# A change to a kernel

A Trainium2 kernel in raw Bass. Each change is traced through the code before it is run; then its result is given, and at the end why.

## The inputs

From the reference program:

~~~python
D_MODEL = 1024
BATCH = 1
SEQ = 256
DEPTH = 4
GRID_W = 64
CTX_LEN = 256
N_MIXERS = 3
N_A = (DEPTH + 2) // 3
N_B = (DEPTH + 1) // 3
N_C = DEPTH // 3
D_FF = 2816
FFN_CONV = 3
A_HEADS = 16
A_KV_HEADS = 4
A_HEAD_DIM = 64
A_WINDOW = 128
A_BLOCK = 128
ROPE_BASE = 10000.0
B_HEADS = 8
B_HEAD_DIM = 128
B_CONV = 3
B_CHUNK = 64
C_HEADS = 4
C_KEY_DIM = 128
C_VAL_DIM = 256
C_GATE_RANK = 16
C_GATE_TAU = 16.0
C_CHUNK = 64
NORM_EPS = 1e-5
DN_ALPHA = (2 * DEPTH) ** 0.25
DN_BETA = (8 * DEPTH) ** -0.25
kernel_name = 'hybrid_interleaved_swa_gdn_gla_prefix_dit'
~~~

The reference program's inputs, by name, type and shape:

~~~text
x: float32 [1, 256, 1024]
c: float32 [1, 1024]
ctx: float32 [1, 256, 1024]
c_ctx: float32 [1024]
ada_w: float32 [4, 1024, 6144]
ada_b: float32 [4, 6144]
ln_g: float32 [4, 2, 1024]
ln_b: float32 [4, 2, 1024]
ffn_w_up: float32 [4, 1024, 5632]
ffn_conv_w: float32 [4, 3, 2816]
ffn_conv_b: float32 [4, 2816]
ffn_w_down: float32 [4, 2816, 1024]
attn_w_qkv: float32 [2, 1024, 1536]
attn_sink: float32 [2, 16]
attn_w_o: float32 [2, 1024, 1024]
gdn_w_in: float32 [1, 1024, 4128]
gdn_conv_w: float32 [1, 3, 3072]
gdn_a_log: float32 [1, 2, 8]
gdn_dt_bias: float32 [1, 2, 8]
gdn_norm_w: float32 [1, 128]
gdn_w_o: float32 [1, 1024, 1024]
gla_w_in: float32 [1, 1024, 3104]
gla_w_gate2: float32 [1, 2, 16, 512]
gla_gate_b: float32 [1, 2, 512]
gla_norm_w: float32 [1, 256]
gla_w_o: float32 [1, 1024, 1024]
~~~

## The kernel

This version passes the check below. Parts that the changes do not touch are left out, as marked.

~~~python
from contextlib import ExitStack, contextmanager
import numpy as np
import concourse.bass as bass
from concourse import mybir
ALU = mybir.AluOpType
ACT = mybir.ActivationFunctionType
AX = mybir.AxisListType
F32 = mybir.dt.float32
F32R = mybir.dt.float32r
U8 = mybir.dt.uint8
P = 128
D = 1024
KT = D // P
# ... lines 14 to 17 left out
DEPTH = 4
# ... lines 19 to 23 left out
MOD = 6 * KT
UNIT = KT * 256
PIECE = UNIT // 4
ADA_N = 512
ADA_BLOCKS = 6 * D // ADA_N
# ... lines 29 to 34 stand in the diff
A_SCALE = A_HD ** -0.5
GRID_W = 64
B_HEADS, B_HD = 8, 128
B_TAIL = 4 * B_HEADS
C_HEADS, C_KD, C_VD, C_RANK, C_TAU = 4, 128, 256, 16, 16.0
# ... lines 40 to 42 left out
NL = len(LEVELS)
# ... lines 44 to 99 left out
class Engine:
    def __init__(self, eng, own, gate):
        self.eng, self.own, self.gate = eng, own, gate
        self.at, self.turn = {}, None
    def skip(self, sem, n=1):
        k = sem.name
        self.at[k] = self.at.get(k, 0) + n
    def next(self, sem, n=1):
        self.skip(sem, n)
        v = self.at[sem.name]
        return v if self.turn is None else v + self.turn[0] * self.turn[1][sem.name]
    def step(self):
        self.skip(self.own)
        return 1
    def count(self):
        return self.next(self.own, 0)
    def stand(self):
        if self.turn is not None:
            self.eng.sem_inc(self.gate, 1)
# ... lines 119 to 121 left out
        before = dict(self.at)
# ... lines 123 to 130 left out
def build(nc, a, out):
    with ExitStack() as ctx:
        top = [nc.sbuf_base + (-nc.sbuf_base) % 64]
        def sb(name, shape, dt=F32, at=None):
            size = int(np.prod(shape[1:])) * (1 if dt == U8 else 4)
            if at is None:
                at = top[0]
                top[0] += (size + 63) // 64 * 64
            assert at + size <= nc.sbuf_usable_end, (name, at + size)
            return nc.alloc_sbuf_tensor_at(name, shape, dt, offset=at)
        sem = lambda n: ctx.enter_context(nc.semaphore(n))
        banks = ctx.enter_context(nc.psum_tensor("bank", [P, 8, 512], F32))
        bank = [banks[:, i, :] for i in range(8)]
        con = sb("con", [P, K_N])
        msk = sb("msk", [P, 2 * NL + 1, P], U8)
        vec = sb("vec", [P, ROWT * P])
        mod = sb("mod", [P, DEPTH, MOD, 2])
        aff = sb("aff", [P, DEPTH, 4, KT, 2])
# ... lines 149 to 151 left out
        w_raw = sb("w_raw", [P, 2, UNIT])
        w_hi = sb("w_hi", [P, 4, PIECE], F32R)
        w_lo = sb("w_lo", [P, 4, PIECE], F32R)
        arow = sb("arow", [P, ADA_N])
        U0 = top[0]
        u_hi = sb("u_hi", [P, KT, TOK], F32R)
# ... lines 158 to 164 stand in the diff
        top[0] += TOK * 4
        sink = sb("sink", [P, 2, A_HEADS])
        nsink = sb("nsink", [P, 2, A_HEADS])
# ... lines 168 to 172 left out
        AR0 = top[0]
        K4 = 2048
# ... lines 175 to 180 stand in the diff
        gs_lo = sb("gs_lo", [P, 4, TOK], F32R, at=AR0 + (FT + 4) * K4)
        cv = sb("cv", [P, 2, TOK], at=AR0 + (FT + 8) * K4)
        sT_kept = sb("sT_kept", [P, KT, 30], at=AR0 + (FT + 10) * K4)
        aq = sb("aq", [P, KT, TOK], at=AR0)
        ak = sb("ak", [P, 2, TOK], at=AR0 + 8 * K4)
        akd = sb("akd", [P, A_KV, TOK], at=AR0 + 10 * K4)
        av = sb("av", [P, TT, 256], at=AR0 + 14 * K4)
        ap_ = sb("ap", [P, 3, 2, TOK], at=AR0 + 16 * K4)
        apt = sb("apt", [P, 3, 2, TOK], at=AR0 + 22 * K4)
        art = sb("art", [P, 2, SEQ], at=AR0 + 28 * K4)
        ast = sb("ast", [P, 5, 4, 2], at=AR0 + 29 * K4)
        bq = sb("bq", [P, B_HEADS, TOK], at=AR0)
        bk = sb("bk", [P, B_HEADS, TOK], at=AR0 + 8 * K4)
        bv = sb("bv", [P, TT, B_HEADS, P], at=AR0 + 16 * K4)
        bo = sb("bo", [P, B_HEADS, TOK], at=AR0 + 24 * K4)
# ... lines 196 to 198 left out
        bsq = sb("bsq", [P, 2, TOK], at=LN0 + 2 * K4)
        H2 = 2 * B_HEADS
        B0 = LN0 + 4 * K4
# ... lines 202 to 204 left out
        btz = sb("tail_z", [B_TAIL, TOK], at=LN0 + 6 * K4)
        bt = [[sb(f"b{n}{d}", [P, 4, P], at=U0 + (3 + 6 * d + i) * K4) for i, n in enumerate(("D", "E", "AT", "NL", "TT", "A"))]
              for d in range(2)]
        bT = sb("bT", [P, 4, P], at=U0 + 15 * K4)
        Z0, E0 = AR0, AR0 + 32 * K4
# ... lines 210 to 213 left out
        zN = [sb(f"zN{d}", [P, ZF], at=Z0 + (2 + 2 * d) * K4) for d in range(2)]
        ztmp = sb("ztmp", [P, 2, 512], at=Z0 + 6 * K4)
        zT = [sb(f"zT{d}", [P, ZF], at=E0 + 2 * d * K4) for d in range(2)]
        kkc = sb("kkc", [P, 32, 32], at=E0 + 4 * K4)
        bT32 = [sb("bT320", [P, 32, 32], at=E0 + 4 * K4), sb("bT321", [P, 32, 32], at=E0)]
        bTT32 = [sb("bTT320", [P, 32, 32], at=U0 + K4), sb("bTT321", [P, 32, 32], at=U0 - K4)]
        C_STAGES = C_HEADS * (NL + 2)
        SCAN = {}
        for first, d, hp in ((20, 0, 0), (C_STAGES + 2, 0, 1), (C_STAGES + 20, 1, 0)):
            for st in range(TT):
                SCAN[first + 4 * st] = (d, hp, st)
        state_bank = lambda d, hp, st: (6, 4)[st % 2] if (d, hp) == (1, 1) else 6
        PROJ = [4, 5, 6, 7, 8, 9, 10, 11, 12, 13, 14, 15, 0, 1, 2, 3]
        cq = sb("cq", [P, C_HEADS, TOK], at=AR0)
        ck = sb("ck", [P, C_HEADS, TOK], at=AR0 + 4 * K4)
        cvt = sb("cvt", [P, TT, C_HEADS * C_VD], at=AR0 + 8 * K4)
        cla = sb("cla", [P, TT, 2 * C_K], at=AR0 + 16 * K4)
        cAT = sb("cAT", [P, C_HEADS, TOK], at=AR0 + 24 * K4)
        ckl = sb("ckl", [P, C_HEADS, TT, P], at=AR0 + 28 * K4)
        cqe = sb("cqe", [P, C_HEADS, TOK], at=U0)
        cqf = sb("cqf", [P, 3, TOK], at=E0)
        ckf = sb("ckf", [P, 3, TOK], at=E0 + 3 * K4)
        co = sb("co", [P, KT, TOK], at=U0 + 8 * K4)
        cg = sb("cg", [P, KT, TOK], at=ADA0)
        cS = sb("cS", [P, C_HEADS, C_VD], at=LN0)
        cF = sb("cF", [P, 3, TOK], at=U0 + 4 * K4)
        cb = sb("cb", [P, 2, TOK], at=LN0 + 4 * K4)
        clow = sb("clow", [33, TOK], at=LN0)
        cw2 = sb("cw2", [33, 2 * C_K], at=LN0 + K4)
        clg = sb("clg", [P, 4, TOK], at=LN0 + 3 * K4)
        ctw = sb("ctw", [P, KT, C_TAIL], at=LN0 + 6 * K4)
# ... lines 245 to 250 stand in the diff
        w_done = sem("piece_multiplied")
        ada_loaded = [sem("ada_loaded_0"), sem("ada_loaded_1")]
        ada_0_loaded = [sem(f"ada_0_loaded_{i}") for i in range(ADA_SLOTS)]
        ada_done = sem("ada_multiplied")
        ada_copied = sem("ada_rows_copied")
        ada_turned = sem("ada_columns_ready")
# ... lines 257 to 259 left out
        mod_ready = sem("modulation_ready")
# ... lines 261 to 264 left out
        xt_copied = sem("x_copied")
# ... lines 266 to 273 left out
        xh_ready = sem("normed_ready")
# ... lines 275 to 362 left out
        own = {e: sem(f"{e}_step") for e in ("sp", "act", "pe", "dve", "pool")}
# ... lines 364 to 380 left out
        KIND = ["attn", "gdn", "gla", "attn"]
# ... lines 382 to 384 left out
        toks = lambda l: slice(CTX if last(l) else 0, TOK)
        seqs = lambda l: (1,) if last(l) else (0, 1)
        half = lambda s: slice(s * CTX, s * CTX + 256)
# ... lines 388 to 391 left out
        column = lambda W, c: W[:, c:c + 256].rearrange("(k p) n -> p k n", p=P)
        k4 = lambda t: t.rearrange("p (k n) -> p k n", k=4)
        ada_half = lambda l, h, c: a["ada_w"][l][h * 512:(h + 1) * 512, c].rearrange("(k p) n -> p k n", p=P)
        block = ctx.enter_context(nc.Block())
        @block.sync
        def _(eng):
            sp = Engine(eng, own["sp"], gates["sp"])
            unit = [0]
            def load(src, ks=KT, shared=False):
                s = unit[0] % 2
                if unit[0] >= 2:
                    eng.wait_ge(w_split, sp.next(w_split, 3 if shared else 4))
                    sp.stand()
                    if shared:
                        eng.wait_ge(w_fourth, sp.next(w_fourth))
                        sp.stand()
                dst = w_raw[:, s, :].rearrange("p (k n) -> p k n", k=ks)
                eng.dma_start(dst, src).then_inc(w_loaded[s], 16)
                unit[0] += 1
            def load_ada(n):
                if n >= ADA_FIRST + 2:
                    eng.wait_ge(ada_done, sp.next(ada_done))
                src = ada_half(0, n % 2, slice(n // 2 * ADA_N, (n // 2 + 1) * ADA_N))
                eng.dma_start(k4(ada_w[:, n % 2, :]), src).then_inc(ada_loaded[n % 2], 16)
            eng.dma_start(con[:], a["consts"]).then_inc(s_con, 16)
            eng.dma_start(sink[:].rearrange("p a b -> p (a b)"),
# ... lines 418 to 424 stand in the diff
            cw = rowv(a["ffn_conv_w"], "l k (r p) -> (l k r) p")
            small += [(3, 0, cw[0:128]), (4, 0, cw[128:256]), (5, 0, cw[256:264]), (5, 8, rowv(a["ffn_conv_b"], "l (r p) -> (l r) p")),
                      (5, 96, rowv(a["c_ctx"], "(r p) -> r p")), (5, 104, rowv(a["c"], "b (r p) -> (b r) p")),
                      (6, 0, rowv(a["gdn_conv_w"][0], "k (r p) -> (k r) p")), (6, 72, a["gdn_norm_w"]),
                      (6, 73, rowv(a["gla_norm_w"], "a (r p) -> (a r) p"))]
            for t, r0, src in small:
                eng.dma_start(rows[r0:r0 + src.shape[0], t, :], src).then_inc(s_con, 16)
# ... lines 432 to 447 stand in the diff
                    eng.wait_ge(ada_done, sp.next(ada_done, ADA_SLOTS))
                    load_ada(ADA_FIRST)
                    load_ada(ADA_FIRST + 1)
                    for n in range(2):
                        load(column(wo, n * 256))
                    for n in range(ADA_FIRST + 2, ADA_UNITS):
                        load_ada(n)
                if KIND[l] == "gdn":
                    w = a["gdn_w_in"][0]
                    for n in PROJ[:2]:
                        load(column(w, n * 256))
# ... lines 459 to 461 left out
                    for n in PROJ[2:]:
                        load(column(w, n * 256))
                    wo = a["gdn_w_o"][slot]
                if KIND[l] == "gla":
                    w = a["gla_w_in"][0]
                    for n in range(2):
                        load(column(w, n * 256))
# ... lines 469 to 473 left out
                    for n in (2, 3, 8, 9, 10, 11, 4, 5, 6, 7):
                        load(column(w, n * 256))
                    wo = a["gla_w_o"][slot]
                for n in range(2 if l == 0 else 0, 4):
                    load(column(wo, n * 256))
# ... lines 479 to 482 left out
                if S:
                    for i in range(2):
                        load(column(up, i * 256 + D_FF))
                        load(column(up, i * 256), shared=(i == 1))
                with sp.loop(FT // 2 - (2 if S else 0), per) as i:
                    load(gate_half(bass.ds(i * 256 + (512 if S else 0) + D_FF, 256)), shared=S)
                    load(gate_half(bass.ds(i * 256 + (512 if S else 0), 256)), shared=S)
                down = a["ffn_w_down"][l]
                down_rows = lambda r: down[r, :].rearrange("(f p) n -> p f n", p=P)
                load(down_rows(slice(0, 256)), 2, S)
                with sp.loop(4, per) as i:
                    load(down_rows(bass.ds(i * 512 + 256, 256)), 2, S)
                    load(down_rows(bass.ds(i * 512 + 512, 256)), 2, S)
                load(down_rows(slice(9 * 256, 10 * 256)), 2, S)
                load(down_rows(slice(10 * 256, 11 * 256)), 2, S)
# ... lines 498 to 502 left out
        def _(eng):
            pool = Engine(eng, own["pool"], gates["pool"])
            unit = [0]
            def split(n=1, pieces=4):
                for _ in range(n):
# ... lines 508 to 510 left out
                    for q in range(pieces):
# ... lines 512 to 514 left out
                        src = w_raw[:, s, q * PIECE:(q + 1) * PIECE]
                        eng.tensor_scalar(w_hi[:, q, :], src, 1.0, 0.0, ALU.mult, ALU.add).then_inc(pool.own, pool.step())
                        eng.wait_ge(pool.own, pool.count())
                        pool.stand()
                        eng.tensor_tensor(w_lo[:, q, :], src, w_hi[:, q, :].bitcast(F32), ALU.subtract).then_inc(w_split, 1)
                    pool.skip(w_done, 4 - pieces)
                    unit[0] += 1
            def new_x(l, w):
                for t in range(KT):
                    eng.wait_ge(uhi_ready, pool.next(uhi_ready))
                    T = toks(l)
                    eng.tensor_scalar(x[:, t, T], x[:, t, T], vec[:, LNG(l, w, t):LNG(l, w, t) + 1],
                                      vec[:, LNB(l, w, t):LNB(l, w, t) + 1], ALU.mult, ALU.add).then_inc(x_ready, 1)
# ... lines 528 to 553 left out
            def linear_attention():
                pool.skip(od_ready, 16)
                for d in range(2):
                    for n in range(C_HEADS * (NL + 2)):
                        N = d * C_STAGES + n
# ... lines 559 to 602 left out
        @block.scalar
        def _(eng):
            act = Engine(eng, own["act"], gates["act"])
# ... lines 606 to 611 stand in the diff
                        eng.wait_ge(u_ready, act.next(u_ready))
                    eng.wait_ge(xh_ready, act.next(xh_ready))
                    for s in seqs(l):
                        eng.activation(u32[:, t % 2, half(s)], x[:, t, half(s)], ACT.Identity,
                                                bias=aff[:, l_aff, 2 * w + 1, t, s:s + 1],
                                                scale=aff[:, l_aff, 2 * w, t, s:s + 1]).then_inc(act.own, act.step())
                    eng.wait_ge(act.own, act.count())
                    eng.activation(u_hi[:, t, S], u32[:, t % 2, S], ACT.Copy).then_inc(uhi_ready, 1)
                    if ada_layer is not None and t in (2, 3):
                        eng.wait_ge(ada_done, act.next(ada_done))
                        load_ada(ada_layer, t - 2, 2 * ADA_N)
            first_u = [0]
            def attention(l):
                slot, T = l // 3, toks(l)
                qts = range(T.start // P, TT)
                for n in range(5):
                    eng.wait_ge(w_done, act.next(w_done, 4))
                    for m in range(2):
                        b = bank[(n % 2) * 2 + m]
                        dst, S = (aq[:, 2 * n + m, T], T) if n < 4 else (ak[:, m, :], slice(0, TOK))
# ... lines 632 to 668 left out
            def delta_net():
# ... lines 670 to 724 left out
                for s in range(TT):
                    for hg in range(2):
                        first = (s, hg) == (0, 0)
# ... lines 728 to 764 left out
            def linear_attention():
# ... lines 766 to 794 left out
                for d in range(2):
                    for n in range(C_HEADS * (NL + 2)):
                        h, v = divmod(n, NL + 2)
                        N = d * C_STAGES + n
# ... lines 799 to 819 left out
                        if step and step[0] == 0:
                            _, hp, st = step
                            tk = slice(st * P, (st + 1) * P)
# ... lines 823 to 841 left out
            def load_ada(l, slot, c):
                eng.dma_start(k4(ada_w[:, slot, :]), ada_half(l, slot, bass.ds(c, ADA_N))).then_inc(ada_loaded[slot], 16)
# ... lines 844 to 846 left out
            def norm_stats(l, w, ada_layer=None):
                S = toks(l)
                strips = slice(S.start // P * 32, P)
# ... lines 850 to 852 left out
                for t in range(KT):
                    if ada_layer is not None and t in (0, 3):
                        eng.wait_ge(ada_done, act.next(ada_done))
                        load_ada(ada_layer, t // 3, ADA_N)
# ... lines 857 to 861 left out
                eng.wait_ge(var_ready, act.next(var_ready))
                eng.activation(srow[strips, :], bank[STAT[w][1]][strips, 0:P], ACT.Sqrt, bias=con[strips, K_COL:K_COL + 1]).then_inc(std_ready, 1)
            eng.wait_ge(vec_ready, act.next(vec_ready, ROWT))
# ... lines 865 to 871 stand in the diff
                if KIND[l] == "attn":
                    attention(l)
                if KIND[l] == "gdn":
# ... lines 875 to 888 left out
                if l == 0:
                    eng.wait_ge(mod_ready, act.next(mod_ready))
                make_u(l, 1, l, l + 1 if more else None)
                def up_pair(i, load):
# ... lines 893 to 901 left out
                    if load:
                        eng.wait_ge(ada_done, act.next(ada_done))
                        act.stand()
                        load_ada(l + 1, 0, i * ADA_N + 3 * ADA_N)
# ... lines 906 to 909 left out
                    if load:
                        eng.wait_ge(ada_done, act.next(ada_done))
                        act.stand()
                        load_ada(l + 1, 1, i * ADA_N + 3 * ADA_N)
# ... lines 914 to 939 left out
                if l + 1 < LAYERS:
                    eng.wait_ge(mod_ready, act.next(mod_ready))
                    make_u(l + 1, 0, l)
        @block.tensor
        def _(eng):
# ... lines 945 to 952 left out
            def column_unit(hi, lo, banks, T, first=None, shared=False):
                for q in range(4):
                    piece(q, shared)
                    for k in (2 * q, 2 * q + 1):
                        if first:
                            first(k)
# ... lines 959 to 964 left out
            def tile_unit(hi, lo, banks, T, between):
                for m in range(2):
# ... lines 967 to 974 left out
                    if m == 1:
                        eng.wait_ge(tile_done, pe.next(tile_done, 2))
                        eng.sem_inc(w_done, 4)
# ... lines 978 to 988 left out
            def attention(l):
                slot, T = l // 3, toks(l)
                qts = range(T.start // P, TT)
                def rotate(t, src):
                    if t >= 2:
                        eng.wait_ge(rot_used, pe.next(rot_used))
# ... lines 995 to 1001 stand in the diff
                            rotate(m, aq[:, m, CTX:])
                for m in (8, 9):
# ... lines 1004 to 1010 left out
                for i in range(len(pairs) + 4):
# ... lines 1012 to 1048 left out
                    if l == 0 and i >= 2 and i % 4 in (2, 3) and (i - 2) // 4 < ADA_BLOCKS - ADA_FIRST // 2:
                        if i == 2:
                            eng.wait_ge(mod_ready, pe.next(mod_ready))
                        elif i % 4 == 2:
                            eng.wait_ge(ada_added, pe.next(ada_added))
                        ada_unit(i % 2, ada_w, i % 2, ada_loaded[i % 2])
                    if l == 0 and i >= 5 and i % 4 == 1:
                        ada_turn(0, 7)
# ... lines 1057 to 1061 left out
            def head_finish(heads):
# ... lines 1063 to 1069 left out
                eng.sem_inc(ss_ready, 1)
# ... lines 1071 to 1075 left out
            def o_tile(heads):
                def first(k):
# ... lines 1078 to 1080 left out
                return first
# ... lines 1082 to 1191 left out
            def delta_net():
# ... lines 1193 to 1237 left out
                for s in range(TT):
                    for hg in range(2):
                        first = (s, hg) == (0, 0)
# ... lines 1241 to 1338 left out
            def ada_unit(h, ring, slot, loaded):
                eng.wait_ge(loaded, pe.next(loaded, 16))
                pe.stand()
                for j in range(4):
                    mm = eng.matmul(bank[7][32 * j:32 * j + 32, :], sT[:, 4 * h + j, :], ring[:, slot, j * ADA_N:(j + 1) * ADA_N],
                                    start=(h == 0), stop=(h == 1))
                mm.then_inc(ada_done, 1)
            def ada_block_unit(h, first=False, last_=False):
                eng.wait_ge(ada_loaded[h], pe.next(ada_loaded[h], 16))
                pe.stand()
                for j in range(4):
                    mm = eng.matmul(bank[7][32 * j:32 * j + 32, :], sT[:, 4 * h + j, :], ada_w[:, h, j * ADA_N:(j + 1) * ADA_N],
                                    start=first, stop=last_)
                mm.then_inc(ada_done, 1)
            def ada_columns():
# ... lines 1354 to 1357 left out
                mm.then_inc(ada_turned, 1)
            def ada_turn(n, b=6):
                eng.wait_ge(ada_copied, pe.next(ada_copied))
                pe.stand()
                for m in range(4):
                    j = n * 4 + m
# ... lines 1364 to 1369 stand in the diff
                return mm
            def rows_of(l, bank_, h=0):
                for b in range(toks(l).start // P, TT):
# ... lines 1373 to 1384 left out
            def variance_sums(l, w):
                for t in range(KT):
                    eng.wait_ge(sq_ready, pe.next(sq_ready))
                    mm = strips(l, bank[STAT[w][1]], meanw[:, 0:32], sq[:, t % 4, :], t == 0, t == KT - 1)
# ... lines 1389 to 1400 stand in the diff
            eng.wait_ge(s_in, pe.next(s_in, 32))
            for t in range(KT):
                if t < ROWT:
                    eng.wait_ge(vec_ready, pe.next(vec_ready))
                for j in range(TT):
                    mm = eng.transpose(bank[t][:, j * P:(j + 1) * P], xin[:, j, t * P:(t + 1) * P], ident)
# ... lines 1407 to 1417 stand in the diff
                if KIND[l] == "attn":
                    attention(l)
                if KIND[l] == "gdn":
# ... lines 1421 to 1425 left out
                for n in range(3):
# ... lines 1427 to 1429 left out
                    column_unit(u_hi, u_lo, (0, 1) if n % 2 == 0 else (2, 3), T,
                                first=o_tile(B_HEADS if KIND[l] == "gdn" else C_HEADS) if n == 0 and KIND[l] != "attn" else None)
# ... lines 1432 to 1434 left out
                if l == 0:
                    eng.wait_ge(mod_ready, pe.next(mod_ready))
                def last_tiles(m):
# ... lines 1438 to 1440 left out
                    else:
                        if more:
                            if l > 0:
                                eng.wait_ge(sT_ready, pe.next(sT_ready))
                            ada_block_unit(0, first=True)
# ... lines 1446 to 1454 left out
                def up_pair(i, first=None):
                    column_unit(u_hi, u_lo, (0, 1), T, first=first, shared=last(l) and first is None)
# ... lines 1457 to 1469 left out
                up_pair(0, u_tile)
# ... lines 1471 to 1478 left out
                if more:
                    eng.wait_ge(mod_ready, pe.next(mod_ready))
# ... lines 1481 to 1525 left out
                eng.sem_inc(w_done, 4)
# ... lines 1527 to 1535 left out
        def _(eng):
            dve = Engine(eng, own["dve"], gates["dve"])
            def mod_add(l, j0, j1, src):
                b = vec[:, ADAB(l, j0):ADAB(l, j1)].unsqueeze(2).to_broadcast([P, j1 - j0, 2])
                return eng.tensor_tensor(mod[:, l, j0:j1], src.rearrange("p (j s) -> p j s", s=2), b, ALU.add)
            def modulation(l, parts=range(6), add=True, by_block=False):
                if by_block:
                    src = bank[6][:, 0:4 * 2 * ADA_BLOCKS].rearrange("p (m b s) -> p b m s", m=4, s=2)
                    b = vec[:, ADAB(l, 0):ADAB(l, MOD)].rearrange("p (b m) -> p b m", m=4).unsqueeze(3).to_broadcast([P, ADA_BLOCKS, 4, 2])
                    eng.tensor_tensor(mod[:, l].rearrange("p (b m) s -> p b m s", m=4), src, b, ALU.add).then_inc(dve.own, dve.step())
                    eng.wait_ge(dve.own, dve.count())
                elif add:
                    J = slice(parts[0] * KT, (parts[-1] + 1) * KT)
                    mod_add(l, J.start, J.stop, bank[6][:, 2 * J.start:2 * J.stop]).then_inc(dve.own, dve.step())
                    eng.wait_ge(dve.own, dve.count())
                part = lambda n: mod[:, l, n * KT:(n + 1) * KT, :]
                for w in range(2):
                    scale, shift = (aff[:, l, 2 * w + k] for k in (0, 1))
                    if 3 * w + 2 in parts:
                        eng.tensor_scalar(gat[:, l, w], part(3 * w + 2), 1.0 / ALPHA, None, ALU.mult).then_inc(dve.own, dve.step())
                    if 3 * w + 1 not in parts:
                        continue
                    eng.tensor_scalar(scale, part(3 * w + 1), 1.0, None, ALU.add).then_inc(dve.own, dve.step())
                    pl, pw = (l - 1, 1) if w == 0 else (l, 0)
                    if pl < 0:
                        eng.tensor_copy(shift, part(0)).then_inc(dve.own, dve.step())
                        continue
                    gain = vec[:, LNG(pl, pw, 0):LNG(pl, pw, 0) + KT].unsqueeze(2).to_broadcast([P, KT, 2])
                    bias = vec[:, LNB(pl, pw, 0):LNB(pl, pw, 0) + KT].unsqueeze(2).to_broadcast([P, KT, 2])
                    eng.wait_ge(dve.own, dve.count())
                    eng.tensor_tensor(shift, scale, bias, ALU.mult).then_inc(dve.own, dve.step())
                    eng.wait_ge(dve.own, dve.count())
                    eng.tensor_tensor(shift, shift, part(3 * w), ALU.add).then_inc(dve.own, dve.step())
# ... lines 1569 to 1574 stand in the diff
                eng.tensor_tensor(u_lo[:, t, S], u32[:, t % 2, S], u_hi[:, t, S].bitcast(F32), ALU.subtract).then_inc(u_ready, 1)
            def residual(l, w, t, b):
                for s in seqs(l):
                    ins = eng.scalar_tensor_tensor(x[:, t, half(s)], bank[b][:, half(s)], gat[:, l, w, t, s:s + 1],
                                                   x[:, t, half(s)], ALU.mult, ALU.add)
# ... lines 1580 to 1589 left out
            def ada_rows():
                eng.wait_ge(ada_done, dve.next(ada_done, 2))
                eng.tensor_copy(arow[:], bank[7][:]).then_inc(ada_copied, 1)
                last_ = slice(2 * ADA_BLOCKS - 2, 2 * ADA_BLOCKS)
# ... lines 1594 to 1596 left out
            def ada_copy(first=False):
                eng.wait_ge(ada_done, dve.next(ada_done, 2))
                dve.stand()
                if not first:
                    eng.wait_ge(ada_turned, dve.next(ada_turned))
                    dve.stand()
                eng.tensor_copy(arow[:], bank[7][:]).then_inc(ada_copied, 1)
            def attention(l):
# ... lines 1605 to 1607 left out
                for t in range(10):
# ... lines 1609 to 1614 left out
                    eng.tensor_tensor(v, v, art[:, t % 2, :], ALU.add).then_inc(rope_done, 1)
# ... lines 1616 to 1620 left out
                for i in range(len(pairs) + 5):
                    if i >= 6 and i % 2 == 0:
                        e = (i - 6) // 2
                        t, q = pairs[2 * e]
                        S = slice(q * P, (q + 2) * P)
# ... lines 1626 to 1628 left out
                    if i < len(pairs):
# ... lines 1630 to 1636 left out
                        eng.tensor_tensor(es, sink[:, slot, 2 * t:2 * t + 2], nm, ALU.add).then_inc(nm_ready, 1)
                    if 0 <= i - 1 < len(pairs):
# ... lines 1639 to 1642 left out
                        eng.tensor_tensor(rec, es, total, ALU.add).then_inc(dve.own, dve.step())
# ... lines 1644 to 1650 left out
                    if l == 0 and 4 <= i <= len(pairs) and i % 4 == 0:
                        ada_copy(i == 4)
                    if l == 0 and i >= 5 and i % 4 == 1:
                        n = ADA_FIRST // 2 + (i - 5) // 4
                        eng.wait_ge(ada_turned, dve.next(ada_turned))
                        dve.skip(ada_turned, -1)
                        mod_add(l, n * 4, n * 4 + 4, bank[7][:, 0:8]).then_inc(ada_added, 1)
                if l == 0:
                    eng.wait_ge(ada_added, ADA_BLOCKS - ADA_FIRST // 2)
# ... lines 1660 to 1663 left out
            def conv(cb, b, w0, w2, S):
                v3 = lambda t, lo, hi: t.rearrange("p (s n) -> p s n", s=2)[:, S[0]:S[-1] + 1, lo:hi]
                eng.scalar_tensor_tensor(v3(cb, 1, 256), v3(b, 0, 255), w0, v3(cb, 1, 256), ALU.mult, ALU.add).then_inc(dve.own, dve.step())
                eng.wait_ge(dve.own, dve.count())
                eng.scalar_tensor_tensor(v3(cb, 0, 255), v3(b, 1, 256), w2, v3(cb, 0, 255), ALU.mult, ALU.add).then_inc(conv_done, 1)
# ... lines 1669 to 1679 left out
            def z_sum(d, i):
# ... lines 1681 to 1685 left out
                eng.tensor_reduce(out, tmp, AX.X, ALU.add).then_inc(dve.own, dve.step())
            def z_product(out, left, right, i):
# ... lines 1688 to 1692 left out
                eng.tensor_reduce(out[:, :, i:i + 4].rearrange("p k i -> p i k"), tmp, AX.X, ALU.add).then_inc(dve.own, dve.step())
            def z_level(d, stage):
                N, U = (t[d][:, 0:1024].rearrange("p (i j) -> p i j", j=32) for t in (zN, zT))
# ... lines 1696 to 1704 left out
            def z_decays():
                for z, src in ((zgi, b_ngc), (zbi, b_nbeta)):
                    eng.tensor_copy(z[:].rearrange("p d (t h) -> p d t h", h=B_HEADS),
                                    src[:].rearrange("p t (d h) -> p d t h", d=2)).then_inc(dve.own, dve.step())
                eng.wait_ge(dve.own, dve.count())
                for z, src in ((zg, zgi), (zb, zbi)):
                    eng.transpose(z[:].rearrange("p a b -> p (a b)"), src[:].rearrange("p a b -> p (a b)")).then_inc(dve.own, dve.step())
                eng.wait_ge(dve.own, dve.count())
                for d in range(2):
                    N = zN[d][:, 0:1024]
# ... lines 1715 to 1742 left out
            def small_columns(part):
# ... lines 1744 to 1748 left out
                if part == 1:
                    eng.wait_ge(raw_ready, dve.next(raw_ready))
                    dt = gdp[:, 1, :].unsqueeze(1).to_broadcast([P, TT, H2])
                    eng.tensor_tensor(b_x[:], raw[:, :, H2:], dt, ALU.add).then_inc(dve.own, dve.step())
# ... lines 1753 to 1755 left out
                if part == 2:
                    eng.wait_ge(sm_b, dve.next(sm_b))
                    eng.scalar_tensor_tensor(b_g[:], b_x[:], 0.0, b_ln[:], ALU.max, ALU.add).then_inc(dve.own, dve.step())
# ... lines 1759 to 1764 left out
                if part == 3:
# ... lines 1766 to 1768 left out
                    eng.tensor_tensor(b_kd[:], v4(bank[6][:, 64:128]), b_ngc[:], ALU.add).then_inc(sm_a, 1)
# ... lines 1770 to 1786 left out
            def delta_net():
# ... lines 1788 to 1836 left out
                for s in range(TT):
                    for hg in range(2):
# ... lines 1839 to 1894 left out
                        for d in range(2):
# ... lines 1896 to 1899 left out
                            else:
                                eng.tensor_tensor(dst, dst, quad(bank[6 + d][:]), ALU.add).then_inc(bo_ready, 1)
# ... lines 1902 to 1912 left out
            def linear_attention():
# ... lines 1914 to 1929 left out
                def scan_update(d, hp, st):
# ... lines 1931 to 1933 left out
                    else:
# ... lines 1935 to 1938 left out
                        eng.tensor_tensor(dst, dst, quad(bank[4 + hp][:]), ALU.add).then_inc(bo_ready, 1)
# ... lines 1940 to 1953 left out
                for N in range(2 * C_STAGES + 3):
# ... lines 1955 to 1975 left out
                    if N >= 3:
                        d, n = divmod(N - 3, C_STAGES)
                        h, v = divmod(n, NL + 2)
                        src = bank[(0, 1, 7)[N % 3]][:].rearrange("p (t n) -> p t n", t=TT)
                        dst = cAT[:, h, :].rearrange("p (t n) -> p t n", t=TT)
                        eng.wait_ge(lv_ready, dve.next(lv_ready))
                        if v == 0:
                            ins = eng.tensor_tensor(dst, src, ident.unsqueeze(1).to_broadcast([P, TT, P]), ALU.mult)
                        elif v == 1:
                            ins = eng.tensor_copy(ckl[:, h], src)
                        else:
                            lv = NL + 1 - v
                            eng.wait_ge(lv_used, dve.next(lv_used, 0))
                            m = msk[:, (NL if d else 0) + lv, :].unsqueeze(1).to_broadcast([P, TT, P])
                            ins = eng.copy_predicated(dst, m, src)
# ... lines 1991 to 2025 left out
            def fourth(s):
# ... lines 2027 to 2030 left out
                src = w_raw[:, s, 3 * PIECE:]
                eng.tensor_scalar(w_hi[:, 3, :], src, 1.0, 0.0, ALU.mult, ALU.add).then_inc(dve.own, dve.step())
                eng.wait_ge(dve.own, dve.count())
                dve.stand()
                eng.tensor_tensor(w_lo[:, 3, :], src, w_hi[:, 3, :].bitcast(F32), ALU.subtract).then_inc(w_fourth, 1)
            def norm(l, w, final=False, behind_mean=None):
                S = toks(l)
                mean = bank[STAT[w][2]][:, S]
                strips = slice(S.start // P * 32, P)
# ... lines 2040 to 2048 left out
                for t in range(KT + 1):
                    if t < KT:
                        ins = eng.tensor_tensor(x[:, t, S], x[:, t, S], rstd, ALU.mult)
                        ins.then_inc(own["dve"] if final else xh_ready, 1)
                        if final:
                            dve.skip(own["dve"])
# ... lines 2055 to 2062 stand in the diff
                eng.wait_ge(rows_t, dve.next(rows_t))
                eng.tensor_copy(vec[:, t * P:t * P + ROWS[t]], bank[t][:, 0:ROWS[t]]).then_inc(vec_ready, 1)
# ... lines 2065 to 2080 stand in the diff
                    attention(l)
                if l == 0:
                    dve.skip(ada_turned)
                    modulation(0, range(2, 6), False)
# ... lines 2085 to 2111 left out
                def up_pair(i, behind=None, final=False):
                    if not more:
                        fourth((U + 1) % 2)
                    for m in range(2):
# ... lines 2116 to 2121 left out
                        eng.scalar_tensor_tensor(v3(cv[:, m, :], 1, 256), v3(bank[m][:], 0, 255), w0,
                                                          v3(cv[:, m, :], 1, 256), ALU.mult, ALU.add).then_inc(dve.own, dve.step())
                        eng.wait_ge(dve.own, dve.count())
                        dve.stand()
                        eng.scalar_tensor_tensor(v3(cv[:, m, :], 0, 255), v3(bank[m][:], 1, 256), w2,
                                                 v3(cv[:, m, :], 0, 255), ALU.mult, ALU.add).then_inc(conv_done, 1)
                    if more and final:
                        eng.wait_ge(ada_turned, dve.next(ada_turned))
                        modulation(l + 1, by_block=True)
# ... lines 2131 to 2180 left out
            for t in range(KT):
                eng.tensor_scalar(x[:, t, S], x[:, t, S], vec[:, LNG(l, 1, t):LNG(l, 1, t) + 1],
                                  vec[:, LNB(l, 1, t):LNB(l, 1, t) + 1], ALU.mult, ALU.add).then_inc(x_fin, 1)
# ... lines 2184 to 2190 left out
def kernel(**inputs):
# ... lines 2192 to 2194 left out
    consts, masks = constants()
# ... lines 2196 to 2204 left out
~~~

## The check

Each version is built for the chip and then run in the instruction-level simulator with its race detector on. The run must end, and the outputs must be finite and agree with the reference within bounds. A version can fail by a data race, a semaphore race, a deadlock, NaN or inf, wrong values, a read of memory that it has not written, or a refusal by the build. The simulator fills memory that was never written with NaN and refuses most reads of bytes that still belong to an earlier tile. The race detector takes semaphore waits and drains, with what follows from them, as order. Queue order serves between TensorE's matmuls and transposes, except in the row-tile case below; on another engine it does not order a compute instruction's write after an earlier compute instruction's read, whatever the distance. It also counts as data races, when nothing orders them, two engines on one PSUM bank and 32-partition quadrant, reads included; two matmuls from different row tiles of one tiling mode into one bank and quadrant; and two Pool instructions in which different Q7 cores both read or both write the same 16 partitions, the cores being counted from each operand's start partition. A wait on an engine's compute instruction covers its earlier compute instructions. Most reads of SBUF or PSUM bytes last written under another tensor's name are refused, padding included.

## Change 1, to the kernel above

~~~diff
--- before.py
+++ after.py
@@ -29,6 +29,7 @@
 ADA_UNITS = 2 * ADA_BLOCKS
 ADA_FIRST = 2 * (2 * D // ADA_N)
 ADA_SLOTS = 6
+ADA_ORDER = (0, 2, 1, 3)
 NEG = -1e30
 A_HEADS, A_KV, A_HD = 16, 4, 64
 A_Q = A_HEADS * A_HD
@@ -158,7 +159,6 @@
         u_lo = sb("u_lo", [P, KT, TOK], F32R)
         ADA0 = top[0]
         ada_w = sb("ada_w", [P, 2, UNIT])
-        ada_0 = sb("ada_0", [P, ADA_SLOTS, UNIT], at=U0)
         LN0 = top[0]
         sq = sb("sq", [P, 4, TOK])
         u32 = sb("u32", [P, 2, TOK])
@@ -175,6 +175,7 @@
         xin = sb("xin", [P, TT, D], at=AR0)
         rows = sb("rows", [P, ROWT, P], at=AR0 + TT * D * 4)
         msk_f = sb("msk_f", [P, 2 * NL + 1, P], at=AR0 + (TT * D + ROWT * P) * 4)
+        ada_0 = sb("ada_0", [P, ADA_SLOTS, UNIT], at=AR0 + 14 * K4)
         xout = sb("xout", [P, 2, D], at=AR0)
         g = sb("g", [P, FT, TOK], at=AR0)
         gs_hi = sb("gs_hi", [P, 4, TOK], F32R, at=AR0 + FT * K4)
@@ -245,6 +246,8 @@
         cel = sb("cel", [P, C_HEADS, TT], at=LN0 + 6 * K4 + 1536)
         s_con = sem("constants_loaded")
         s_in = sem("inputs_loaded")
+        msk_loaded = sem("masks_loaded")
+        mod_first = sem("modulation_of_first_tiles_ready")
         w_loaded = [sem("unit_loaded_0"), sem("unit_loaded_1")]
         w_split = sem("piece_split")
         w_fourth = sem("fourth_piece_split")
@@ -418,7 +421,6 @@
                           a["attn_sink"].rearrange("(o s) h -> o (s h)", o=1).to_broadcast([P, 2 * A_HEADS])).then_inc(s_con, 16)
             for n, w in enumerate((a["gdn_a_log"], a["gdn_dt_bias"])):
                 eng.dma_start(gdp[:, n, :], w.rearrange("o d h -> o (d h)").to_broadcast([P, 2 * B_HEADS])).then_inc(s_con, 16)
-            eng.dma_start(msk_f[:].rearrange("p a b -> p (a b)"), a["masks"]).then_inc(s_con, 16)
             rowv = lambda t, pat: t.rearrange(pat, p=P)
             small = [(0, 0, rowv(a["ada_b"][0:2], "l (r p) -> (l r) p")), (1, 0, rowv(a["ada_b"][2:4], "l (r p) -> (l r) p")),
                      (2, 0, rowv(a["ln_g"], "l w (r p) -> (l w r) p")), (2, 64, rowv(a["ln_b"], "l w (r p) -> (l w r) p"))]
@@ -432,16 +434,21 @@
             eng.dma_start(xin[:, 0:2, :], a["ctx"][0].rearrange("(t p) d -> p t d", p=P)).then_inc(s_in, 16)
             eng.dma_start(xin[:, 2:4, :], a["x"][0].rearrange("(t p) d -> p t d", p=P)).then_inc(s_in, 16)
             for n in range(ADA_FIRST):
+                if n == ADA_FIRST // 2:
+                    load(column(a["attn_w_qkv"][0], 0))
                 if n >= ADA_SLOTS:
                     eng.wait_ge(ada_done, sp.next(ada_done))
-                src = ada_half(0, n % 2, slice(n // 2 * ADA_N, (n // 2 + 1) * ADA_N))
+                c = ADA_ORDER[n // 2] * ADA_N
+                src = ada_half(0, n % 2, slice(c, c + ADA_N))
                 eng.dma_start(k4(ada_0[:, n % ADA_SLOTS, :]), src).then_inc(ada_0_loaded[n % ADA_SLOTS], 16)
+            load(column(a["attn_w_qkv"][0], 256))
+            eng.dma_start(msk_f[:].rearrange("p a b -> p (a b)"), a["masks"]).then_inc(msk_loaded, 16)
             for l in range(LAYERS):
                 slot = l // 3
                 if l > 0:
                     sp.skip(u_ready, 2 * KT)
                 if KIND[l] == "attn":
-                    for n in range(6):
+                    for n in range(2 if l == 0 else 0, 6):
                         load(column(a["attn_w_qkv"][slot], n * 256))
                     wo = a["attn_w_o"][slot]
                 if l == 0:
@@ -606,6 +613,10 @@
             def make_u(l_aff, w, l, ada_layer=None):
                 S = toks(l)
                 for t in range(KT):
+                    if (l, w, t) == (0, 0, 0):
+                        eng.wait_ge(mod_first, act.next(mod_first))
+                    if (l, w, t) == (0, 0, 4):
+                        eng.wait_ge(mod_ready, act.next(mod_ready))
                     if first_u[0] < 2:
                         first_u[0] += 1
                     else:
@@ -865,7 +876,6 @@
             eng.wait_ge(st_zero, act.next(st_zero))
             eng.activation(sT[:, :, 0:2].rearrange("p k s -> p s k"), vec[:, CVEC:CVEC + 16].rearrange("p (s k) -> p s k", s=2),
                            ACT.Silu).then_inc(st_ready, 1)
-            eng.wait_ge(mod_ready, act.next(mod_ready))
             make_u(0, 0, 0)
             for l in range(LAYERS):
                 T = toks(l)
@@ -995,7 +1005,7 @@
                     eng.matmul(bank[4 + t % 2][:, 0:SEQ], con[:, K_ROT:K_ROT + P], src, start=True, stop=True).then_inc(rot_ready, 1)
                 for n in range(5):
                     column_unit(u_hi, u_lo, (0, 1) if n % 2 == 0 else (2, 3), T if n < 4 else slice(0, TOK),
-                                first=u_tile if n == 0 else None)
+                                first=(first_tile if l == 0 else u_tile) if n == 0 else None)
                     for m in (2 * n - 2, 2 * n - 1):
                         if m >= 0:
                             eng.wait_ge(q_copied, pe.next(q_copied))
@@ -1364,6 +1374,11 @@
                     dst = bank[b][:, j * 2:j * 2 + 2] if isinstance(n, int) else bank[b][:, bass.ds(j * 2, 2)]
                     mm = eng.matmul(dst, arow[:, m * P:(m + 1) * P], con[:, K_SEL:K_SEL + 2], start=True, stop=True)
                 mm.then_inc(ada_turned, 1)
+            def ada_blocks(h):
+                for n in range(4 * h, 4 * h + 4):
+                    ada_unit(n % 2, ada_0, n % ADA_SLOTS, ada_0_loaded[n % ADA_SLOTS])
+                    if n % 2 == 1:
+                        ada_turn(ADA_ORDER[n // 2])
             def strips(l, bank_, weights, src, start, stop):
                 for b in range(toks(l).start // P, TT):
                     mm = eng.matmul(bank_[32 * b:32 * b + 32, 0:P], weights, src[:, b * P:(b + 1) * P], start=start, stop=stop)
@@ -1389,12 +1404,16 @@
                     mm.then_inc(var_ready if t == KT - 1 else sq_used, 1)
                 eng.wait_ge(dev_ready, pe.next(dev_ready))
                 rows_of(l, bank[STAT[w][3]]).then_inc(rstd_ready, 1)
+            def first_tile(k):
+                if k == KT // 2:
+                    ada_blocks(1)
+                u_tile(k)
             def u_tile(k):
                 if k not in seen:
                     seen.add(k)
                     eng.wait_ge(u_ready, pe.next(u_ready))
             seen = set()
-            eng.wait_ge(s_con, pe.next(s_con, 16 * 18))
+            eng.wait_ge(s_con, pe.next(s_con, 16 * 17))
             for t in range(ROWT):
                 R = ROWS[t]
                 eng.transpose(bank[t][:, 0:R], rows[0:R, t, :], ident[0:R, 0:R]).then_inc(rows_t, 1)
@@ -1407,11 +1426,7 @@
                 mm.then_inc(xt_done, 1)
             eng.wait_ge(xt_copied, pe.next(xt_copied, KT))
             eng.wait_ge(st_ready, pe.next(st_ready))
-            for n in range(ADA_FIRST):
-                if n >= 2 and n % 2 == 0:
-                    ada_turn(n // 2 - 1)
-                ada_unit(n % 2, ada_0, n % ADA_SLOTS, ada_0_loaded[n % ADA_SLOTS])
-            ada_turn(ADA_FIRST // 2 - 1)
+            ada_blocks(0)
             for l in range(LAYERS):
                 T = toks(l)
                 seen.clear()
@@ -1569,6 +1584,15 @@
                     eng.tensor_tensor(scale, scale, gain, ALU.mult).then_inc(dve.own, dve.step())
                 eng.wait_ge(dve.own, dve.count())
                 eng.sem_inc(mod_ready, 1)
+            def modulation_first(h):
+                for j in (4 * h, KT + 4 * h):
+                    mod_add(0, j, j + 4, bank[6][:, 2 * j:2 * j + 8]).then_inc(dve.own, dve.step())
+                eng.wait_ge(dve.own, dve.count())
+                t = slice(4 * h, 4 * h + 4)
+                eng.tensor_scalar(aff[:, 0, 0, t, :], mod[:, 0, KT + 4 * h:KT + 4 * h + 4, :], 1.0, None, ALU.add).then_inc(dve.own, dve.step())
+                eng.tensor_copy(aff[:, 0, 1, t, :], mod[:, 0, t, :]).then_inc(dve.own, dve.step())
+                eng.wait_ge(dve.own, dve.count())
+                eng.sem_inc(mod_ready if h else mod_first, 1)
             def u_low(l, t):
                 S = toks(l)
                 eng.wait_ge(uhi_ready, dve.next(uhi_ready))
@@ -2055,8 +2079,7 @@
                     if t >= 1 and not final:
                         u_low(l, t - 1)
             eng.memset(sT[:], 0.0).then_inc(st_zero, 1)
-            eng.wait_ge(s_con, dve.next(s_con, 16 * 18))
-            eng.tensor_copy(msk[:], msk_f[:]).then_inc(dve.own, dve.step())
+            eng.wait_ge(s_con, dve.next(s_con, 16 * 17))
             eng.tensor_scalar(nsink[:], sink[:], -1.0, None, ALU.mult).then_inc(dve.own, dve.step())
             eng.sem_inc(g_done, 2)
             for t in range(ROWT):
@@ -2065,16 +2088,20 @@
             for t in range(KT):
                 eng.wait_ge(xt_done, dve.next(xt_done))
                 eng.tensor_copy(x[:, t, :], bank[t][:]).then_inc(xt_copied, 1)
-            for n in range(ADA_FIRST // 2):
-                ada_copy(n == 0)
-            eng.wait_ge(ada_turned, dve.next(ada_turned))
-            modulation(0, range(2))
-            eng.wait_ge(xt_copied, dve.next(xt_copied, KT))
-            for t in range(KT + 1):
-                if t < KT:
-                    eng.sem_inc(xh_ready, 1)
-                if t >= 1:
-                    u_low(0, t - 1)
+            for h in range(2):
+                ada_copy(True)
+                ada_copy()
+                eng.wait_ge(ada_turned, dve.next(ada_turned))
+                modulation_first(h)
+                if h == 0:
+                    eng.wait_ge(xt_copied, dve.next(xt_copied, KT))
+                eng.sem_inc(xh_ready, 4)
+                for t in range(4 * h, 4 * h + 4):
+                    if t == KT - 1:
+                        eng.wait_ge(msk_loaded, dve.next(msk_loaded, 16))
+                        eng.tensor_copy(msk[:], msk_f[:]).then_inc(dve.own, dve.step())
+                        eng.wait_ge(dve.own, dve.count())
+                    u_low(0, t)
             for l in range(LAYERS):
                 T = toks(l)
                 if KIND[l] == "attn":
~~~

### Trace

1. Hunks in order.
 - `ADA_ORDER = (0, 2, 1, 3)` is new.
 - `ada_0` moves from `U0` to `AR0 + 14 * K4`.
 - Semaphores `msk_loaded` and `mod_first` are added.
 - SP: the mask DMA leaves `s_con` and goes later on `msk_loaded`; two `w_raw` loads move forward; ada sources are permuted; the layer-0 loop starts at unit 2.
 - ACT: the `mod_ready` wait moves into `make_u` at t = 4, and `mod_first` is waited at t = 0.
 - PE: `first_tile` replaces `u_tile` for layer 0, n = 0; `ada_blocks(h)` replaces the block loop; the `s_con` count is 17.
 - DVE: `modulation_first`; the `msk` copy moves to t = 7; the startup runs in two halves over banks 6 and 7.

2. Space and overlap of the moved `ada_0`. `UNIT` is 8·256 = 2048 floats, 8 KiB, so six slots take 48 KiB = 24 `K4`, from 14 to 38 `K4` past `AR0`. `bT320` sits at `E0 + 4 * K4`, with `E0 = AR0 + 32 * K4`, and is 4 KiB, so it already ends at 38 `K4`. The maximum does not grow. Below it, `xin` takes 0 to 8 `K4`. The small rows use tables 0 to 6, and if `ROWT` is 7 `rows` ends at 9.75 `K4`. `msk_f` has 2·NL+1 rows of 512 bytes; `LEVELS` is left out, and it reaches 14 `K4` only above NL = 8. For 128 positions, seven binary levels end at 13.5 `K4`.

3. `s_con` count: con 1, sink 1, gdp 2, and `small` 4+4+2+3 = 13. That is 17, with the masks formerly 18. Both printed waits use 16·17. Any wait in a left-out line cannot be checked.

4. SP order. `ADA_FIRST` is 8. n = 0..3 load slots 0..3; at n = 4 unit 0 goes to `w_raw` slot 0 with no wait; n = 4, 5 follow. n = 6 waits `ada_done` 1 and n = 7 waits 2, before rewriting slots 0 and 1. Unit 1 then loads, and then the masks. Does the reuse race with PE? PE increments `ada_done` with the last matmul of unit 0, after its four reads of slot 0, and matmuls complete in order. The second fill of each slot semaphore is issued after PE passed the first wait, so no wait can be met by the wrong fill. The layer loop resumes with unit 2, whose `w_split` wait of 4 is unchanged. The later `sp.next(ada_done, ADA_SLOTS)` reaches 8, as before.

5. Block order against data. n = 0,1 take block 0; 2,3 block 2; 4,5 block 1; 6,7 block 3. `ada_turn(ADA_ORDER[n // 2])` puts block b at bank 6 columns 8b to 8b+8. `modulation_first(0)` uses j = 0 and 8, columns 0:8 and 16:24, hence blocks 0 and 2. For h = 1, j = 4 and 12 take 8:16 and 24:32, blocks 1 and 3. `aff` scale is part 1 plus one and shift is part 0, what `modulation(0, range(2))` gave with `pl < 0`. Shapes are [P,4,2] on both sides. Values agree.

6. Counts of the ada handshake. DVE, h = 0: `ada_copy(True)` waits done 2; `ada_copy()` waits done 4 and turned 1; then turned 2. For h = 1: done 6, done 8 with turned 3, then 4. PE waits `ada_copied` 1, 2, 3, 4. Does `ada_copy(True)` at h = 1 overwrite `arow` under a reading matmul? Turned 2 was already waited, and it covers both earlier turns. Every counter leaves startup at its old value.

7. PSUM. Bank 7: each even unit follows an `ada_turn` that waited the previous `ada_copied`, so DVE has finished reading. The Trainium skill's PSUM page makes a same-bank, same-quadrant access by two engines an error, so bank 6 needs the same test. PE's first h = 1 write there is `ada_turn(1)`, after `ada_copied` 3. DVE issues that copy only after `modulation_first(0)` waited `dve.own`, so the reads of bank 6 are over. A matmul with `start=True` clears bits and not other columns' data, as that page states, so columns 0:8 survive. The open projection group uses banks 0 and 1, clear of 6 and 7.

8. Is there a cycle from placing `ada_blocks(1)` at k = 4? PE first needs `u_ready` 1..4 and `w_split` pieces. DVE h = 0 needs only `ada_blocks(0)`, then raises `xh_ready` by 4 and runs `u_low` 0..3. ACT passes `mod_first` and t = 0..3, and stops at t = 4 on `mod_ready`. PE reaches k = 4 and runs units 4..7, whose DMAs depend only on `ada_done` 2. DVE, finished with u_low 3, serves copies 3 and 4, raises `mod_ready`, and ACT resumes. At t = 7 DVE waits `msk_loaded`; SP issued that DMA before any `w_split` wait. No cycle in the printed waits.

9. Same-engine and cross-engine reads. `vec` is written by DVE and read in `mod_add`: the chain through `xt_copied`, PE and `ada_done` covers it. `mod_add` writes are waited before `tensor_scalar` and `tensor_copy` read them, and those are waited before `sem_inc`. ACT's reads of `aff` tiles 0..3 and DVE's writes of 4..7 touch disjoint bytes. x is covered by `xt_copied` KT before the first `xh_ready`, which serves the second half too. ACT's former `mod_ready` wait is counted once still, so later `next` values hold.

10. Later writers of the arena. Can attention overwrite `ada_0` or `msk_f` early? ACT writes `aq` and `ak` after `w_done`, which follows PE's tile 7. Tile 7's `u_ready` follows the `msk` copy's own wait and PE's eight ada units. The printed layout puts `akd` over `msk_f`, and `av`, `ap`, `apt` and `art` over `ada_0`; these depend on projections or rotations issued after the units. `msk` itself is waited on `dve.own` long before `copy_predicated`. Pool's attention lines are left out.

11. Weighing. The riskiest access is PE's ada work inside an open group with the second write of bank 6; `ada_copied` 3, issued after the `dve.own` wait in `modulation_first(0)`, orders it. The arena reuse is closed by `u_ready` for tile 7. What remains is in left-out lines: NL, any other `s_con` wait, and the two extra semaphores against the 256 on the core, of which some are reserved. The forecast is that the version passes.

Verdict before the run: it passes the check (chance of passing: 87 in 100).

### Result

The version deadlocked.

~~~text
DeadlockException: Deadlock detected!
simulate(): machine quiescent with 49 timeline(s) still parked — deadlock:
  core 0 I-17071: parked on SemWait { wait: SyncWait { sync_type: semaphore, id: 138, ant_name: Some("u_hi_ready"), wait_mode: sem_ge_imm, wait_value: Some(17), wait_reg: None }, receive_overhead_ns: 7 }
  core 0 I-3104: parked on SemWait { wait: SyncWait { sync_type: semaphore, id: 103, ant_name: Some("modulation_of_first_tiles_ready"), wait_mode: sem_ge_imm, wait_value: Some(2), wait_reg: None }, receive_overhead_ns: 4 }
  core 0 I-312: parked on SemWait { wait: SyncWait { sync_type: semaphore, id: 139, ant_name: Some("u_ready"), wait_mode: sem_ge_imm, wait_value: Some(24), wait_reg: None }, receive_overhead_ns: 0 }
[cut]
~~~

## Trying a fix

The message parks one timeline on `modulation_of_first_tiles_ready` at least 2. That is `mod_first`, which `modulation_first(0)` raises only once. The change waits for it in `make_u` under `(l, w, t) == (0, 0, 0)`, but the parameters are `l_aff, w, l`. The startup call `make_u(0, 0, 0)` matches and takes count 1. At the end of layer 0, `make_u(l + 1, 0, l)` is `make_u(1, 0, 0)`, matches again and asks for 2. ACT has made 8 + 8 tiles, so the wait for `u_hi_ready` 17 is DVE's `u_low`, starving behind it; the wait for `u_ready` 24 is likely SP's in left-out lines. The message is cut. The t = 4 test has the same slip and would take a second extra `mod_ready`. A repair must select only the startup call, which `l_aff` does.

~~~diff
--- before.py
+++ after.py
@@ -614,7 +614,7 @@
                 S = toks(l)
                 for t in range(KT):
-                    if (l, w, t) == (0, 0, 0):
+                    if (l_aff, w, t) == (0, 0, 0):
                         eng.wait_ge(mod_first, act.next(mod_first))
-                    if (l, w, t) == (0, 0, 4):
+                    if (l_aff, w, t) == (0, 0, 4):
                         eng.wait_ge(mod_ready, act.next(mod_ready))
                     if first_u[0] < 2:
~~~

Among the printed calls only `make_u(0, 0, 0)` has `l_aff` 0 with `w` 0, so `mod_first` is waited once and `mod_ready` once at startup, as before the change. The call for layer 1 keeps its own `mod_ready` wait ahead of it. The patch adds no wait, storage or access. The remaining risk is a race or wrong value that the deadlock hid, chiefly in arena reuse through left-out lines; the printed orderings close it, so passing is likely. Chance of passing: 90 in 100.

The patched version passed the check.

The run confirms that both guards, tested on `l_aff`, let the program finish with every check met; the patched version was not run on a chip. The patch cures the fault and gives up nothing of the change: the two-half startup stays. No run tested the t = 4 hunk alone, so it rests on the code. That the wait for `u_ready` 24 is SP's stays a guess at left-out lines. The message names no engine for the wait on `u_hi_ready` 17 either: the try gives it to DVE's `u_low`, but Pool's `new_x` waits on the same semaphore, so this too is a guess. The cause rests on neither. The printed code shows no other place to mend.

## Why change 1 failed

A guard inside a helper selects every call whose bound arguments match it, and each pass through `act.next(mod_first)` asks for one increment more. The rule comes from the code and the message. Before the change, `make_u` held no such guard: the startup wait for `mod_ready` stood outside it, directly before `make_u(0, 0, 0)`. A chip would hang too: the Trainium skill's page on debugging hangs names an unsatisfiable semaphore wait as a cause (not run).

The trace in hindsight. Step 8 followed the new waits through startup only and closed with "No cycle in the printed waits". Step 9 then said "ACT's former `mod_ready` wait is counted once still", which is false. Both assumed that the guards fire in one call; no step listed the calls of `make_u`. Step 7 also says that each even unit follows an `ada_turn`. Unit 0 follows none: PE's wait for `xt_copied` frees bank 7 for it, so that slip has no effect.

All of its calls that matter are printed, the guards too. Binding each to the signature, and setting the waits against the increments of `mod_first`, would have shown the fault before the run.

Step 11 therefore ranked the wrong place as riskiest, and its "What remains is in left-out lines" is false. The mask count of step 3 and the handshake counts of step 6 hold, and the patched version runs with both as they were.

To carry over. When a wait is moved inside a helper behind a guard on its parameters, bind every printed call to the signature, count how often the guard fires, and compare that with the increments of the semaphore.
